# A change to a kernel

A Trainium2 kernel in raw Bass. Each change is traced through the code before it is run; then its result is given, and at the end why.

## The inputs

From the reference program:

~~~python
D_MODEL = 1024
BATCH = 1
SEQ = 256
DEPTH = 1
N_MIXERS = 2
RMS_EPS = 1e-6
GN_EPS = 1e-6
NEG_INF = -1e30
NSA_HEADS = 16
NSA_HEAD_DIM = 64
NSA_KV_GROUPS = 4
NSA_Q_PER_GROUP = NSA_HEADS // NSA_KV_GROUPS
NSA_WIDTH = NSA_HEADS * NSA_HEAD_DIM
NSA_KV_WIDTH = NSA_KV_GROUPS * NSA_HEAD_DIM
CMP_BLOCK = 32
CMP_STRIDE = 16
CMP_HIDDEN = 256
SLC_BLOCK = 64
SLC_TOPN = 16
SLC_Q_BLOCK = 32
WIN_SIZE = 512
WIN_Q_BLOCK = 128
FORCED_SCORE = 1e3
NSA_PROJ = NSA_WIDTH + 6 * NSA_KV_WIDTH + 3 * NSA_HEADS + 3 * NSA_WIDTH
REL_BUCKETS = 32
REL_MAX_DIST = 128
RET_HEADS = 4
RET_QK_DIM = 256
RET_V_DIM = 512
RET_QK_WIDTH = RET_HEADS * RET_QK_DIM
RET_WIDTH = RET_HEADS * RET_V_DIM
RET_CHUNK = 128
ROPE_BASE = 10000.0
RET_PROJ = 2 * RET_QK_WIDTH + 2 * RET_WIDTH
DEPTH_2 = 2
D_MIX = D_MODEL
SB_WIDTH = D_MIX // 2
CONV_WIDTH = D_MIX - SB_WIDTH
SB_HEAD_DIM = 64
SB_HEADS = SB_WIDTH // SB_HEAD_DIM
CONV_K = 3
Q_BLOCK = 128
D_FF = 7 * D_MODEL // 2
N_EXPERTS = 8
TOP_K = 2
def setup_inputs(seed=0):
    out = dict(first_inputs(seed))
    for name, value in second_inputs(seed + 1).items():
        if name != "x":
            out[name + "_2"] = value
    return out
def setup_inputs(seed=0):
    import zlib
    import numpy as np
    out = dict(_drawn_inputs(seed))
    spreads = {}
    factors = {'q_norm_g_2': 5.585,
     'k_norm_g_2': 4.736,
     'conv_b_2': 3.216,
     'attn_out_g_2': 2.892,
     'ple_norm_g_2': 81.075,
     'conv_out_g_2': 3.533,
     'ffn_norm_g_2': 4.069}
    for name, (base, spread) in spreads.items():
        noise = np.random.default_rng([zlib.crc32(name.encode()), seed]).standard_normal(out[name].shape)
        drawn = base * np.exp(spread * noise) if base else spread * noise
        out[name] = __import__('jax').numpy.asarray(drawn.astype(out[name].dtype))
    for name, factor in factors.items():
        out[name] = (out[name] * factor).astype(out[name].dtype)
    return out
~~~

## The kernel

This version passes the check below. Parts that the changes do not touch are left out, as marked.

~~~python
from contextlib import ExitStack
import numpy as np
import concourse.bass as bass
from concourse import mybir
F32 = mybir.dt.float32
F32R = mybir.dt.float32r
I32 = mybir.dt.int32
U32 = mybir.dt.uint32
ALU = mybir.AluOpType
ACT = mybir.ActivationFunctionType
AX = mybir.AxisListType.X
P = 128
S = 256
NT = S // P
D = 1024
KD = D // P
NB = 512
KU = 4
NH, DH, NG = 16, 64, 4
RG = NH // NG
KV0, G0, Z0 = NH * DH, NH * DH + 6 * NG * DH, NH * DH + 6 * NG * DH + 3 * NH
# ... lines 22 to 27 stand in the diff
LREV = 384
SHIFTS = 3
SH = 8
FF = 3584
# ... lines 32 to 35 left out
SPL = 3
AHEAD = SPL - 1
UNITS_ROUND = 2 * NFB * 2 + FF // (KU * P) * 2
# ... lines 39 to 50 left out
def weight_units():
    def block(m, c0, n=NB, kt=KD):
        return [(m, k, min(KU, kt - k), c0, n) for k in range(0, kt, KU)]
    def ffn(w1, w3, w2):
        out = []
        for b in range(NFB):
            out += block(w1, b * NB) + block(w3, b * NB)
        for k in range(0, FF // P, KU):
# ... lines 59 to 69 stand in the diff
    def mix(i):
        out = []
        for b in range(6):
            out += block(("w_in_2", i), b * NB)
        return out + [(("w_o_2", i), k, KU, c, NB) for k in (KU, 0) for c in (0, NB)]
    def ple(i):
        gate = [block(("ple_gate_w_2", i), c) for c in (0, NB)]
        proj = [block(("ple_proj_w_2", i), c, kt=2) for c in (0, NB)]
        return sum(proj + gate if i else [gate[0], proj[0], gate[1], proj[1]], [])
    before = nsa + mix(0) + ffn("dense_w1_2", "dense_w3_2", "dense_w2_2") + ple(0) + mix(1)
# ... lines 80 to 86 stand in the diff
        at += n
    out["ple1"] = out["ffn1"]
    return out
def build(nc, t, out):
# ... lines 91 to 97 stand in the diff
        nblk += n
# ... lines 99 to 109 stand in the diff
    last_ple_end = [1, 2, 4, 6]
    for j in range(4):
        block_end[B["ple0"] + j] = U["ple0"] + ple_end[j]
    before, per_round, after = weight_units()
    assert len(before) == U["ffn1"] and len(per_round) == UNITS_ROUND
    with ExitStack() as ctx:
        def sb(name, shape, dt=F32, scope=ctx):
            return scope.enter_context(nc.sbuf_tensor(name, shape, dt))
        def fill(name, used, scope=ctx):
# ... lines 119 to 123 left out
        whi = sb("whi", [P, SPL, KU * NB], F32R)
        wlo = sb("wlo", [P, SPL, KU * NB], F32R)
# ... lines 126 to 128 left out
        xh, xl = xx[:, :, 0, :], xx[:, :, 1, :]
# ... lines 130 to 134 left out
        ident, ntri, nones, negm, stri, ones, place_ = (part("square")[:, i * P:(i + 1) * P] for i in range(7))
# ... lines 136 to 142 left out
        st = sb("st", [P, 64])
        epst = sb("epst", [P, 1])
        nround = sb("nround", [1, 1], I32)
        fill("common_end", 256 + 32 + 32)
# ... lines 147 to 155 stand in the diff
            vs = sb("vs", [P, 2, NT, NG * DH], scope=nsa)
            cbias = sb("cbias", [P, NT, NH, NC_], scope=nsa)
            cmpw = sb("cmpw", [P, CB + 6 * DH], scope=nsa)
            pos2 = cmpw[:, 0:CB].rearrange("p (a m) -> p a m", a=2)
            w2k = cmpw[:, CB:CB + 4 * DH].rearrange("p (j s d) -> p j s d", j=2, s=2)
            w2v = cmpw[:, CB + 4 * DH:].rearrange("p (j d) -> p j d", j=2)
            kcT = sb("kcT", [P, NG * NC_], scope=nsa)
            gate = sb("gate", [P, NT, 3 * NH], scope=nsa)
            cst = sb("cst", [P, 3, NT * NH], scope=nsa)
            grow = sb("grow", [P, NT, NH], scope=nsa)
            ast_ = sb("ast", [P, 16, 3, RG], scope=nsa)
            fill("nsa_end", 4 * (NT * NH * NC_ + CB + 6 * DH + NG * NC_ + NT * 3 * NH + 3 * NT * NH + NT * NH
                                 + 16 * 3 * RG) + 16, scope=nsa)
            with ExitStack() as early:
                with ExitStack() as a:
                    oh = sb("oh", [SHIFTS * (NBUCK + 1), 512 + LREV + SHIFTS * NH], scope=a)
# ... lines 172 to 186 stand in the diff
                ob = sb("ob", [P, NT, D], scope=late)
                sg = sb("sg", [P, 2, RG, S], scope=late)
                pT = sb("pT", [P, 2, RG, NT, P], scope=late)
                zt = sb("zt", [P, NT, NB], scope=late)
# ... lines 191 to 249 left out
        ps = ctx.enter_context(nc.psum_tensor("ps", [P, 8, NB], F32))
# ... lines 251 to 254 left out
        def sem(name, each_round=0):
            per[name] = each_round
            return ctx.enter_context(nc.semaphore(name))
        unit_loaded = [sem(f"unit_loaded{s}", 16 * UNITS_ROUND // RAW) for s in range(RAW)]
        high_done, low_done, half_used = (sem(n, 2 * UNITS_ROUND) for n in ("high_done", "low_done", "half_used"))
        banks_free = [sem(f"banks_free{i}", BLOCKS_ROUND // 2) for i in range(2)]
# ... lines 261 to 299 left out
        q_turned = sem("q_turned")
# ... lines 301 to 327 left out
        window_high = sem("window_high")
        hc_turned = sem("hc_turned")
        rev_stored = sem("rev_stored")
        kcvc_product = sem("kcvc_product")
        cmp_scores = sem("cmp_scores")
# ... lines 333 to 341 left out
        z_done = sem("z_done")
# ... lines 343 to 366 left out
        con_loaded = sem("con_loaded")
        cmp_loaded = sem("cmp_loaded")
        oh_loaded = sem("oh_loaded")
        rev_ready = sem("rev_ready")
        xl_done = sem("xl_done")
        qT_done = sem("qT_done")
# ... lines 373 to 378 stand in the diff
        pT_done = sem("pT_done")
        yl_done = sem("yl_done")
        qk_normed = sem("qk_normed")
# ... lines 382 to 387 left out
        class Prog:
# ... lines 389 to 393 left out
            def through(self, b):
                end = block_end[b] if not (self.post and b >= B["ple1"]) else U["ple1"] + last_ple_end[b - B["ple1"]]
                return self.at(half_used, 2 * end)
            def freed(self, b):
                count = len([x for x in range(b % 2, b + 1, 2) if x not in z_blocks])
# ... lines 399 to 404 stand in the diff
        def dense_out(T, half):
            return ps[:, 2 * half + T, :]
        spread_place = ps[:, pair(B["ffn0"] + 1), 0:S]
# ... lines 408 to 422 left out
        def factor(T):
            return st[:, 8 + T:9 + T]
# ... lines 425 to 433 left out
        def _(sp):
# ... lines 435 to 440 left out
            def load(u, unit, e=None):
                n = unit[2] * unit[4]
                s = u % RAW
                if u >= RAW:
                    sp.wait_ge(low_done, g.at(low_done, 2 * (u - RAW + 1)))
                src = t["w_moe"][bass.ds(e, 1), u - U["ffn1"], :, 0:n].rearrange("a p n -> p (a n)") \
                    if e is not None else t["w_fixed"][u if not g.post else u - U["ple1"] + len(before), :, 0:n]
                sp.dma_start(raw[:, s, 0:n], src).then_inc(unit_loaded[s], 16)
# ... lines 449 to 496 left out
        @block_.gpsimd
        def _(pool):
            def small(semaphore, dst, src):
# ... lines 500 to 505 stand in the diff
            pool.wait_ge(rev_ready, 1)
            pool.dma_start(bias_dram, revb[:].unsqueeze(1).broadcast_to([NH, P, LREV])).then_inc(rev_stored, 16)
            pool.wait_ge(rev_stored, 16)
            pool.wait_ge(window_low, 1)
            pool.dma_start(bias[:], bass.AP(tensor=bias_dram.tensor, offset=P - 1,
                                            ap=[[LREV - 1, P], [P * LREV, NH], [1, S]])).then_inc(bias_loaded, 16)
            pool.wait_ge(o_evac, 1)
            small(postg_loaded, postg[:], t["post_norm_gain"][0:1].broadcast_to([P, D]))
            for i in range(2):
                pool.wait_ge(mixl_done, 2 * i + 2)
                small(p_loaded, pt_in[:], t["pt"][i])
                if i == 0:
# ... lines 518 to 520 left out
                    pool.dma_start(tokens_dram.rearrange("a p d -> p a d"),
                                   zeros[:].unsqueeze(1).broadcast_to([P, 2 * NE + 1, D])).then_inc(rows_cleared, 16)
# ... lines 523 to 553 left out
            pool.tensor_tensor(h[:], h[:], y_low[:], ALU.add).then_inc(low_added, 1)
# ... lines 555 to 559 left out
        def _(act):
            g = Prog()
            def step(ins):
                g.n += 1
                ins.then_inc(act_step, 1)
                act.wait_ge(act_step, g.n)
            AC = nc.scalar.activation
            def split_to(u, then=None):
                while g.split <= u:
                    v = g.split
                    n = unit_columns(v, g.post)
                    act.wait_ge(unit_loaded[v % RAW], g.at(unit_loaded[v % RAW], 16 * (v // RAW + 1)))
                    for half in range(2):
                        if v >= SPL:
                            last = half if unit_columns(v - SPL, g.post) == n else 1
                            act.wait_ge(half_used, g.at(half_used, 2 * (v - SPL) + last + 1))
                        c = slice(half * n // 2, (half + 1) * n // 2)
                        if then and half and v == u:
                            then()
                        AC(whi[:, v % SPL, c], raw[:, v % RAW, c], ACT.Copy).then_inc(high_done, 1)
                    g.split += 1
# ... lines 581 to 600 left out
            def start_router(u):
# ... lines 602 to 605 left out
                AC(p_high_1[:], pt_in[:], ACT.Copy).then_inc(ph_done, 1)
                split_to(u + 1)
                for half in range(2):
                    b = B["o1"] + 2 + half
                    c = slice(half * NB, (half + 1) * NB)
                    for T in range(NT):
                        if half and T == 0:
                            act.wait_ge(h_row, 1)
                        else:
                            act.wait_ge(banks_free[b % 2], g.freed(b))
# ... lines 616 to 641 left out
            def flat(x):
                return x.rearrange("p a n -> p (a n)")
            def evac(b, dst, src=None, func=ACT.Copy):
                act.wait_ge(half_used, g.through(b))
                AC(dst, both(b) if src is None else src, func).then_inc(banks_free[b % 2], 1)
            def evac_scaled(b, k, dst, n=NB, func=ACT.Copy):
                act.wait_ge(half_used, g.through(b))
                act.wait_ge(factor_done, k + 1)
                for T in range(NT):
                    ins = AC(dst[:, T], ps[:, pair(b) + T, 0:n], func, scale=factor(T))
                ins.then_inc(banks_free[b % 2], 1)
            act.wait_ge(first_gain_loaded, 16)
            for half in range(2):
                act.wait_ge(xt_loaded[half], 16)
                for q in range(2):
                    for j in tiles(half, q):
# ... lines 658 to 670 stand in the diff
            for T in range(NT):
                for s in range(2):
# ... lines 673 to 685 stand in the diff
                    for s in range(2):
                        AC(kd[:, i, T, :, s, :], ps[:, pair(b) + T, 0:NG * DH].rearrange("p (g d) -> p g d", d=DH),
# ... lines 688 to 717 stand in the diff
            def att(i):
                if 1 <= i < 16:
                    k = i - 1
# ... lines 721 to 724 left out
                    src = ps[:, 4 + 2 * (k % 2):6 + 2 * (k % 2), :].rearrange(
                        "p b (r t n) -> p (b r) t n", r=2, t=NT)
                    AC(pT[:, k % 2, :, 0:T + 1, :], src[:, :, 0:T + 1, :], ACT.Copy).then_inc(pT_done, 1)
# ... lines 728 to 754 left out
            for i in range(2):
# ... lines 756 to 762 left out
                act.wait_ge(half_used, g.through(b))
# ... lines 764 to 774 left out
            def copy_part(b, dst, free, n):
                act.wait_ge(half_used, g.through(b))
# ... lines 777 to 780 left out
            def dense():
                ub, bb = U["ffn0"], B["ffn0"]
                for f in range(NFB):
                    split_to(ub + 4 * f + 1 + AHEAD)
                    if f == 0:
                        act.wait_ge(factor_spread, 2)
                        AC(dense_cols, spread_place, ACT.Copy).then_inc(factor_copied, 1)
# ... lines 788 to 797 left out
            def expert(last_extra):
                ub, bb, fb = U["ffn1"], B["ffn1"], NFB
                def turn(f):
                    act.wait_ge(hidden_turned, g.at(hidden_turned, f + 1))
                    AC(mTh[:, f * KU:(f + 1) * KU, :], ps[:, 6 + f % 2, :].rearrange("p (k n) -> p k n", k=KU),
                       ACT.Copy).then_inc(hidden_high, 1)
# ... lines 804 to 822 left out
            def mix(i):
# ... lines 824 to 886 left out
                for j in range(2):
                    ins = AC(xh[:, mix_tile(2 + j), :].rearrange("p (t n) -> p t n", t=NT), pv_place(j), ACT.Copy,
                             scale=ogain[:, i, 2 + j:3 + j])
# ... lines 890 to 950 left out
        def _(dve):
            g = Prog()
            def step(ins):
                g.n += 1
                ins.then_inc(dve_step, 1)
                dve.wait_ge(dve_step, g.n)
            V = nc.vector
            def split_to(u):
                while g.split <= u:
                    v = g.split
                    n = unit_columns(v, g.post)
                    for half in range(2):
                        dve.wait_ge(high_done, g.at(high_done, 2 * v + half + 1))
                        c = slice(half * n // 2, (half + 1) * n // 2)
                        V.tensor_tensor(wlo[:, v % SPL, c], raw[:, v % RAW, c], whi[:, v % SPL, c].bitcast(F32),
                                        ALU.subtract).then_inc(low_done, 1)
                    g.split += 1
            def split_half():
                v, half = g.split, g.half
                c = slice(half * KU * NB // 2, (half + 1) * KU * NB // 2)
                dve.wait_ge(high_done, 2 * v + half + 1)
                V.tensor_tensor(wlo[:, v % SPL, c], raw[:, v % RAW, c], whi[:, v % SPL, c].bitcast(F32),
                                ALU.subtract).then_inc(low_done, 1)
                g.split, g.half = v + half, 1 - half
            def invert_root(k):
                dve.wait_ge(root_done, k + 1)
                V.reciprocal(st[:, 8:10], st[:, 2:4]).then_inc(factor_done, 1)
# ... lines 978 to 990 left out
            for half in range(2):
                for q in range(2):
                    dve.wait_ge(xh_done, normed(0, half, q))
                    for j in tiles(half, q):
                        ins = V.scalar_tensor_tensor(out=xl[:, j, :], in0=xt[:, j, :], scalar=gains[:, 0, j:j + 1],
# ... lines 996 to 1012 stand in the diff
                    q = slice(s * DH, (s + 1) * DH)
                    src = ps[q, 4 + 2 * kv:6 + 2 * kv, :].rearrange("p b n -> p (b n)")
# ... lines 1015 to 1032 stand in the diff
                    ins = V.tensor_copy(
                        hcR[:, half, j, :].rearrange("p (g r c) -> p g r c", g=2, r=RG),
# ... lines 1035 to 1050 stand in the diff
                    ps[:, 4 + j, 0:NT * 8 * NC_].rearrange("p (t i c) -> p t i c", t=NT, i=8),
                    cbias[:].rearrange("p t (i j) c -> p j t i c", j=2)[:, j], ALU.add)
            step(ins)
            lcv = lc[:].rearrange("p t h c -> p (t h) c")
            step(V.tensor_reduce(cst[:, 0, :], lcv, AX, ALU.max))
# ... lines 1056 to 1062 stand in the diff
            step(V.reciprocal(cst[:, 2, :], cst[:, 1, :]))
# ... lines 1064 to 1074 stand in the diff
                        src.rearrange("p (h d) -> p h d", d=DH),
# ... lines 1076 to 1082 stand in the diff
                    T, half = (i // 2) % 2, (i // 4) % 2
                    grp = 2 * half + i % 2
                    nk = (T + 1) * P
                    dve.wait_ge(scores_done, i + 1)
# ... lines 1087 to 1102 left out
                if i >= 2 and (i - 2) % 2:
# ... lines 1104 to 1114 left out
                    V.tensor_tensor(
                        ob[:, T, half * NB:(half + 1) * NB].rearrange("p (h d) -> p h d", d=DH),
                        ps[:, 2 + (k // 2) % 2, :].rearrange("p (h d) -> p h d", d=DH),
                        gs.unsqueeze(2).broadcast_to([P, 8, DH]), ALU.mult).then_inc(o_evac, 1)
            def z_product(n):
                br, half = n // 2, n % 2
                dve.wait_ge(z_done, n + 1)
                dve.wait_ge(o_evac, max(1, 2 * (n - 1) + 1))
                c = slice(half * NB, (half + 1) * NB)
                if br == 0:
                    V.tensor_tensor(y[:, :, c], zt[:], ob[:, :, c], ALU.mult).then_inc(z_used, 1)
                else:
                    step(V.tensor_tensor(ob[:, :, c], zt[:], ob[:, :, c], ALU.mult))
                    V.tensor_tensor(y[:, :, c], y[:, :, c], ob[:, :, c], ALU.add).then_inc(z_used, 1)
                dve.wait_ge(z_used, n + 1)
            def y_low_part(half):
                dve.wait_ge(yh_done, half + 1)
                V.tensor_tensor(xl[:, half * KU:(half + 1) * KU, :],
                                ps[:, 4 + 2 * half:6 + 2 * half, :].rearrange("p b (k n) -> p (b k) n", n=S),
                                xh[:, half * KU:(half + 1) * KU, :].bitcast(F32),
# ... lines 1135 to 1141 stand in the diff
                elif kind == "y":
                    z_product(i)
                elif kind == "z" and i < 23:
# ... lines 1145 to 1152 left out
            for i in range(2):
# ... lines 1154 to 1156 left out
                dve.wait_ge(half_used, g.through(b))
# ... lines 1158 to 1162 left out
                if i == 0:
                    dve.wait_ge(post_squares, 2)
                    V.tensor_scalar(st[:, 4:6], st[:, 4:6], 1.0 / D, EPS, ALU.mult, ALU.add).then_inc(post_summed, 1)
            dve.wait_ge(post_product, 2)
            for b in (B["nsa_out"], B["nsa_out"] + 1):
                dve.wait_ge(banks_free[b % 2], g.freed(b))
# ... lines 1169 to 1177 left out
            def dense():
                ub, bb = U["ffn0"], B["ffn0"]
                cols = dense_cols.unsqueeze(1).broadcast_to([P, 4, S])
# ... lines 1181 to 1185 left out
                def low(f):
                    dve.wait_ge(hidden_high, f + 1)
                    V.tensor_tensor(hTl[:, f * KU:(f + 1) * KU, :], hidden,
                                    hTh[:, f * KU:(f + 1) * KU, :].bitcast(F32), ALU.subtract).then_inc(hidden_low, 1)
                for f in range(NFB):
# ... lines 1191 to 1194 left out
                    dve.wait_ge(half_used, g.through(b))
# ... lines 1196 to 1200 left out
                    dve.wait_ge(banks_free[b % 2], g.freed(b))
                    V.tensor_tensor(gate_, gate_, cols, ALU.mult).then_inc(gate_scaled, 1)
# ... lines 1203 to 1207 left out
                    dve.wait_ge(half_used, g.through(b))
# ... lines 1209 to 1226 left out
            def expert(extra):
                ub, bb = U["ffn1"], B["ffn1"]
                def turn(f):
                    dve.wait_ge(hidden_high, g.at(hidden_high, NFB + f + 1))
                    k = slice(f * KU, (f + 1) * KU)
                    V.tensor_tensor(mTl[:, k, :], ps[:, 6 + f % 2, :].rearrange("p (k n) -> p k n", k=KU),
                                    mTh[:, k, :].bitcast(F32), ALU.subtract).then_inc(hidden_low, 1)
# ... lines 1234 to 1526 left out
        def _(pe):
            g = Prog()
            mm = nc.tensor.matmul
            def turn(dst, src, idn=None):
                return nc.tensor.transpose(dst, src, ident if idn is None else idn)
            def split_view(u, nk, n):
                s = u % SPL
                return (whi[:, s, 0:nk * n].rearrange("p (k n) -> p k n", k=nk),
                        wlo[:, s, 0:nk * n].rearrange("p (k n) -> p k n", k=nk))
            def products(u, nk, n, hi, lo, k0, outs, first, last, middle=None, halves=(0, 1), norm=None):
                wh, wl = split_view(u, nk, n)
                for half in halves:
                    if half and middle:
                        middle()
                    ks = range(half * nk // 2, (half + 1) * nk // 2)
# ... lines 1542 to 1565 left out
                    pe.wait_ge(low_done, g.at(low_done, 2 * u + half + 1))
# ... lines 1567 to 1569 left out
                    ins.then_inc(half_used, 1)
            def tile_of(x):
                return lambda k, T: x[:, k, T * P:(T + 1) * P]
            def block(u, b, hi, lo, kt=KD, n=NB, nt=NT, units=None, norm=None, between=None):
                bank = pair(b)
                outs = [ps[:, bank + T, 0:n] for T in range(nt)]
                start_block(b)
                ku = units or KU
                nu = -(-kt // ku)
                for i in range(nu):
                    if i and between:
                        between()
                    products(u + i, min(ku, kt - i * ku), n, hi, lo, i * ku, outs, i == 0, i == nu - 1,
                             (lambda: turn_rows(norm, 1)) if norm and i == 0 else None, norm=norm)
            def start_block(b):
                back = b - 2 if b - 2 not in z_blocks else B["z"] - (2 if (b - B["z"]) % 2 == 0 else 1)
                if back >= 0:
                    pe.wait_ge(banks_free[back % 2], g.freed(back))
# ... lines 1588 to 1593 left out
            def turn_rows(k, half):
                if k in (2, 5):
# ... lines 1596 to 1598 left out
                    else:
                        pe.wait_ge(banks_free[b % 2], g.freed(b))
# ... lines 1601 to 1611 left out
                for j, T in pairs:
                    if (k, half, j, T) == (5, 1, KU, 1):
                        pe.wait_ge(banks_free[b % 2], g.freed(b))
# ... lines 1615 to 1622 left out
            for T in range(NT):
                for c in range(0, NC_, SHIFTS):
                    i0 = 256 + P * T - CS * c - (CB - 1)
                    o = (T * NC_ + c) * NH
                    ins = mm(ps[:, 5, o:o + SHIFTS * NH], oh[:, i0:i0 + P], tabx[:], start=True, stop=True)
# ... lines 1628 to 1638 stand in the diff
                               kc2[:, T, a].rearrange("p s d -> p (s d)"))
            ins.then_inc(kc_turned, 1)
            block(U["q"] + 2, B["q"] + 1, *X)
            block(U["kv_s"], B["kv_s"], *X)
            pe.wait_ge(banks_free[(B["q"]) % 2], g.freed(B["q"]))
# ... lines 1644 to 1651 stand in the diff
            for i in range(2):
                for a in range(NG):
                    for T in range(NT):
# ... lines 1655 to 1715 stand in the diff
                    k = i - 2
# ... lines 1717 to 1722 stand in the diff
                        o = ps[:, 2 + (k // 2) % 2, (k % 2) * RG * DH + r * DH:(k % 2) * RG * DH + (r + 1) * DH]
                        rr = (r % 2) * 2 + r // 2
                        for kt in range(T + 1):
# ... lines 1726 to 1764 left out
            for k in range(2):
                for i in range(2):
                    if k == 0:
                        if i == 0:
                            pe.wait_ge(z_done, 6)
# ... lines 1770 to 1775 left out
            def unit_T(u, b, v, norm=None):
                if v == 0:
                    start_block(b)
                wh, wl = split_view(u, KU, NB)
                for half in range(2):
                    if norm is not None and v == 0 and half:
                        turn_rows(norm, 1)
                    ks = range(half * KU // 2, (half + 1) * KU // 2)
                    pe.wait_ge(high_done, g.at(high_done, 2 * u + half + 1))
# ... lines 1785 to 1823 left out
            def wide_unit(u, b, v):
                if v == 0:
                    start_block(b)
                wh, wl = split_view(u, KU, NB)
                for half in range(2):
                    ks = range(half * KU // 2, (half + 1) * KU // 2)
# ... lines 1830 to 2004 left out
            def last_ple():
# ... lines 2006 to 2016 left out
                for T in range(NT):
                    o, rows = ps[:, pair(b) + T, :], slice(T * P, (T + 1) * P)
                    for u in (ub + 4, ub + 5):
                        wh, wl = split_view(u, KU, NB)
                        pe.wait_ge(high_done, g.at(high_done, 2 * u + 2))
# ... lines 2022 to 2025 left out
                        pe.wait_ge(low_done, g.at(low_done, 2 * u + 2))
# ... lines 2027 to 2035 left out
            pe.wait_ge(high_done, 2 * U["ffn1"] + 2)
# ... lines 2037 to 2048 left out
            pe.wait_ge(banks_free[(B["o1"] + 2) % 2], g.freed(B["o1"] + 2))
            pe.wait_ge(banks_free[(B["o1"] + 3) % 2], g.freed(B["o1"] + 3))
# ... lines 2051 to 2080 left out
            g.r = rounds
            g.post = True
            last_ple()
# ... lines 2084 to 2089 stand in the diff
        if _slot % 4 == 3:
            NSA_ORDER.append(("s", 2 + _slot // 4))
        NSA_ORDER.append(("z", 8 + _slot))
# ... lines 2093 to 2120 left out
    before, per_round, after = weight_units()
# ... lines 2122 to 2130 left out
def packed_cmp(given):
    pos = [given[n][0].reshape(CB // 2, 2 * DH).T for n in ("nsa_cmp_k_pos", "nsa_cmp_v_pos")]
    w2k = given["nsa_cmp_k_w2"][0].reshape(2, P, DH)
    w2v = given["nsa_cmp_v_w2"][0].reshape(2, P, DH)
# ... lines 2135 to 2198 left out
~~~

## The check

Each version is built for the chip and then run in the instruction-level simulator with its race detector on. The run must end, and the outputs must be finite and agree with the reference within bounds. A version can fail by a data race, a semaphore race, a deadlock, NaN or inf, wrong values, a read of memory that it has not written, or a refusal by the build. The simulator fills memory that was never written with NaN and refuses most reads of bytes that still belong to an earlier tile.

## Change 1, to the kernel above

~~~diff
--- before.py
+++ after.py
@@ -22,6 +22,7 @@
 CB, CS = 32, 16
 NC_ = (S - CB) // CS + 1
 HC = 256
+CW = 64
 NBUCK, MAXD = 32, 128
 SC = DH ** -0.5
 MASKED = -1e30 / SC
@@ -59,11 +60,12 @@
             out += [(w2, k, KU, 0, NB), (w2, k, KU, NB, NB)]
         return out
     nsa = block("nsa_w_in", KV0)
+    nsa += [("nsa_w_in", 0, KD, G0, 3 * NH)]
     nsa += block("nsa_w_in", 0) + block("nsa_w_in", NB)
-    nsa += block("nsa_w_in", KV0 + NB) + block("nsa_w_in", KV0 + 2 * NB)
-    nsa += [("nsa_w_in", 0, KD, G0, 3 * NH)]
-    nsa += [("nsa_cmp_k_w1", 0, 8, 0, HC), ("nsa_cmp_k_w1", 8, 8, 0, HC)]
-    nsa += [("nsa_cmp_v_w1", 0, 8, 0, HC), ("nsa_cmp_v_w1", 8, 8, 0, HC)]
+    nsa += block("nsa_w_in", KV0 + NB)
+    window, compress = block("nsa_w_in", KV0 + 2 * NB), [(m, k, 8, 0, HC) for m in ("nsa_cmp_k_w1", "nsa_cmp_v_w1")
+                                                         for k in (0, 8)]
+    nsa += [window[0], compress[0], window[1]] + compress[1:]
     for b in range(6):
         nsa += block("nsa_w_in", Z0 + b * NB)
     nsa += [("nsa_w_out", k, KU, c, NB) for k in (0, KU) for c in (0, NB)]
@@ -80,7 +82,7 @@
     return before, ffn("moe_w1_2", "moe_w3_2", "moe_w2_2"), ple(1)
 def first_unit_of():
     at, out = 0, {}
-    for name, n in (("kv_c", 2), ("q", 4), ("kv_s", 2), ("kv_w", 2), ("gate", 1), ("cmp", 4), ("z", 12),
+    for name, n in (("kv_c", 2), ("gate", 1), ("q", 4), ("kv_s", 2), ("kv_w_cmp", 6), ("z", 12),
                     ("nsa_out", 4), ("in0", 12), ("o0", 4), ("ffn0", UNITS_ROUND), ("ple0", 6), ("in1", 12),
                     ("o1", 4), ("ffn1", UNITS_ROUND)):
         out[name] = at
@@ -91,7 +93,7 @@
     U = first_unit_of()
     B = {}
     nblk = 0
-    for name, n in (("kv_c", 1), ("q", 2), ("kv_s", 1), ("kv_w", 1), ("gate", 1), ("cmp", 2), ("z", 6),
+    for name, n in (("kv_c", 1), ("q", 2), ("kv_s", 1), ("kv_w", 1), ("cmp", 1), ("z", 6),
                     ("nsa_out", 2), ("in0", 6), ("o0", 4), ("ffn0", BLOCKS_ROUND), ("ple0", 4),
                     ("in1", 6), ("o1", 4), ("ffn1", BLOCKS_ROUND)):
         B[name] = nblk
@@ -99,11 +101,14 @@
     z_blocks = range(B["z"], B["z"] + 6)
     B["ple1"] = B["ffn1"]
     block_end = {}
-    for name, n, units in (("kv_c", 1, 2), ("q", 2, 2), ("kv_s", 1, 2), ("kv_w", 1, 2), ("gate", 1, 1),
-                           ("cmp", 2, 2), ("z", 6, 2), ("nsa_out", 2, 2), ("in0", 6, 2), ("o0", 4, 1),
+    for name, n, units in (("kv_c", 1, 2), ("q", 2, 2), ("kv_s", 1, 2), ("z", 6, 2), ("nsa_out", 2, 2), ("in0", 6, 2), ("o0", 4, 1),
                            ("ffn0", BLOCKS_ROUND, 2), ("in1", 6, 2), ("o1", 4, 1), ("ffn1", BLOCKS_ROUND, 2)):
         for j in range(n):
             block_end[B[name] + j] = U[name] + (j + 1) * units
+    kv_w_units = (U["kv_w_cmp"], U["kv_w_cmp"] + 2)
+    cmp_units = (U["kv_w_cmp"] + 1, U["kv_w_cmp"] + 3, U["kv_w_cmp"] + 4, U["kv_w_cmp"] + 5)
+    block_end[B["kv_w"]] = kv_w_units[1] + 1
+    block_end[B["cmp"]] = cmp_units[3] + 1
     for j in range(2):
         block_end[B["nsa_out"] + j] = U["nsa_out"] + 3 + j
     ple_end = [2, 3, 5, 6]
@@ -147,9 +152,7 @@
         with ExitStack() as nsa:
             with ExitStack() as a:
                 kc2 = sb("kc2", [P, NT, 2 * NG, 2, DH], scope=a)
-                XW = 2 * (CB // 2) * NG * NC_
-                XT = XW + P - NG * NC_
-                xw = sb("xw", [P, XT], scope=a)
+                xw = sb("xw", [P, CB, CW], scope=a)
             bias = sb("bias", [P, NH, S], scope=nsa)
             qT = sb("qT", [P, NH // 2, S], scope=nsa)
             kT = sb("kT", [P, 2, NG, S], scope=nsa)
@@ -172,15 +175,16 @@
                     tabx = oh[:, 512 + LREV:]
                     revb = sb("revb", [NH, LREV], scope=a)
                     kd = sb("kd", [P, 2, NT, NG, 2, DH], scope=a)
-                    xwh = sb("xwh", [P, XT], F32R, scope=a)
-                    xwl = sb("xwl", [P, XT], F32R, scope=a)
+                    xwc = sb("xwc", [P, CB, 2 * CW], F32R, scope=a)
                 with ExitStack() as a:
-                    hc = sb("hc", [NG * NC_, 2, HC], scope=a)
+                    hc = sb("hc", [P, 2, HC], scope=a)
                     hcT = sb("hcT", [P, 2, 2, NG * NC_], scope=a)
                     hcR = sb("hcR", [P, 2, 2, 8 * NC_], scope=a)
                     vcb = sb("vcb", [8 * NC_, 2, 8, DH], scope=a)
                     lcT = sb("lcT", [8 * NC_, 2 * NT, P], scope=a)
                     lc = sb("lc", [P, NT, NH, NC_], scope=a)
+            gateT = hc[0:3 * NH, 0, :]
+            fold = cst[:].rearrange("p a n -> p (a n)")[:, 0:NG * NC_]
             y = tok
             xt = tok[:].rearrange("p t (k n) -> p (t k) n", n=S)
             with ExitStack() as late:
@@ -373,6 +377,12 @@
         window_low = sem("window_low")
         kT_done = sem("kT_done")
         hcT_done = sem("hcT_done")
+        hcT_made = sem("hcT_made")
+        fold_set = sem("fold_set")
+        gate_pad_set = sem("gate_pad_set")
+        gate_turned = sem("gate_turned")
+        gate_copied = sem("gate_copied")
+        gate_ready = sem("gate_ready")
         kcT_done = sem("kcT_done")
         lcT_done = sem("lcT_done")
         vcb_done = sem("vcb_done")
@@ -399,6 +409,10 @@
                 return self.at(banks_free[b % 2], count)
         def pair(b):
             return 2 * (b % 2)
+        def cmp_out_bank(a):
+            return (4, 5, 7, 6)[a]
+        def z_bank(n):
+            return 2 if n == 1 else 0
         dense_diag, dense_cols = tok[:, 0, 0:S], tok[:, 0, S:2 * S]
         def wide(b):
             return 4 * ((b - B["ffn0"]) % 2)
@@ -500,6 +514,8 @@
                 pool.dma_start(dst, src).then_inc(semaphore, 16)
             small(oh_loaded, oh[:], t["c_onehot"])
             pool.memset(epst[:], EPS).then_inc(eps_set, 1)
+            pool.memset(whi[:, U["gate"] % SPL, KD * 3 * NH:KD * 3 * NH + P - 3 * NH], 0.0).then_inc(gate_pad_set, 1)
+            pool.memset(wlo[:, U["gate"] % SPL, KD * 3 * NH:KD * 3 * NH + P - 3 * NH], 0.0).then_inc(gate_pad_set, 1)
             pool.wait_ge(unit_loaded[1], 16)
             small(con_loaded, con[:, FIRST:], t["small"][:, FIRST:])
             small(cmp_loaded, cmpw[:], t["c_cmp"])
@@ -658,13 +674,13 @@
                         ins = AC(xh[:, j, :], xt[:, j, :], ACT.Copy, scale=gains[:, 0, j:j + 1])
                     ins.then_inc(xh_done, 1)
                 split_to(half)
-            split_to(U["q"])
+            split_to(U["gate"])
             act.wait_ge(eps_set, 1)
             act.wait_ge(x_loaded, 16)
             root(0)
             act.wait_ge(tab_product, 1)
             AC(revb[:], ps[0:NH, 4, 0:LREV], ACT.Copy).then_inc(rev_ready, 1)
-            split_to(U["q"] + 1)
+            split_to(U["q"])
             b = B["kv_c"]
             act.wait_ge(half_used, g.through(b))
             act.wait_ge(factor_done, 1)
@@ -673,13 +689,17 @@
                     ins = AC(kc2[:, T, :, s, :], ps[:, pair(b) + T, :].rearrange("p (g d) -> p g d", d=DH), ACT.Copy,
                              scale=factor(T))
             ins.then_inc(banks_free[b % 2], 1)
+            split_to(U["q"] + 2)
+            act.wait_ge(gate_turned, 1)
+            for T in range(NT):
+                ins = AC(gate[:, T], ps[:, 7, T * 3 * NH:(T + 1) * 3 * NH], ACT.Sigmoid, scale=factor(T))
+            ins.then_inc(gate_ready, 1)
             for i in range(2):
                 split_to(U["q"] + 2 * i + 3)
                 evac_scaled(B["q"] + i, 0, tok[:, :, i * NB:(i + 1) * NB])
             act.wait_ge(windows_done, 1)
-            AC(xwh[:], xw[:], ACT.Copy).then_inc(window_high, 1)
-            for i in range(2):
-                split_to(U["kv_s"] + 2 * i + 3)
+            AC(xwc[:, :, 0:CW], xw[:], ACT.Copy).then_inc(window_high, 1)
+            def evac_kv(i):
                 b = B["kv_s"] + i
                 act.wait_ge(half_used, g.through(b))
                 for T in range(NT):
@@ -688,30 +708,31 @@
                            ACT.Copy, scale=factor(T))
                     ins = AC(vs[:, i, T, :], ps[:, pair(b) + T, NG * DH:NB], ACT.Copy, scale=factor(T))
                 ins.then_inc(banks_free[b % 2], 1)
-                if i == 0:
-                    act.wait_ge(q_turned, 1)
-                    AC(flat(qT[:]), flat(ps[:, 4:8, :]), ACT.Copy).then_inc(qT_done, 1)
-            split_to(U["gate"] + 2)
-            b = B["gate"]
-            evac_scaled(b, 0, gate, 3 * NH, ACT.Sigmoid)
+            split_to(cmp_units[0])
+            evac_kv(0)
+            act.wait_ge(q_turned, 1)
+            AC(flat(qT[:]), flat(ps[:, 4:8, :]), ACT.Copy).then_inc(qT_done, 1)
+            split_to(cmp_units[3])
+            evac_kv(1)
+            split_to(U["z"])
+            AC(st[:, 60:61], epst[:, 0:1], ACT.Silu)
+            evac(B["cmp"], hc[:], ps[:, pair(B["cmp"]):pair(B["cmp"]) + 2, 0:HC])
+            act.wait_ge(hc_turned, 1)
+            AC(hcT[:].rearrange("p a j n -> p (a j n)"), ps[:, 2, 0:4 * NG * NC_], ACT.Silu).then_inc(hcT_made, 1)
             act.wait_ge(k_turned, 1)
             AC(kT[:].rearrange("p a g n -> p (a g n)"), flat(ps[:, 4:8, :]), ACT.Copy).then_inc(kT_done, 1)
-            for kv in range(2):
-                split_to(U["cmp"] + 2 * kv + 3)
-                b = B["cmp"] + kv
-                evac(b, hc[:, kv, :], ps[0:NG * NC_, pair(b), 0:HC], ACT.Silu)
-            split_to(U["z"] + 2)
+            split_to(U["z"] + 3)
             act.wait_ge(cmp_logits, 1)
             AC(lc[:], lc[:], ACT.Exp, scale=SC).then_inc(cmp_exp, 1)
-            split_to(U["z"] + 3)
             def z_silu(n):
                 b = B["z"] + n
                 act.wait_ge(half_used, g.through(b))
                 if n:
                     act.wait_ge(z_used, n)
                 for T in range(NT):
-                    ins = AC(zt[:, T, :], ps[:, T, :], ACT.Silu, scale=factor(T))
+                    ins = AC(zt[:, T, :], ps[:, z_bank(n) + T, :], ACT.Silu, scale=factor(T))
                 ins.then_inc(z_done, 1)
+            split_to(U["z"] + 4)
             z_silu(0)
             split_to(U["z"] + 5)
             z_silu(1)
@@ -996,17 +1017,21 @@
                                                      in1=xh[:, j, :].bitcast(F32), op0=ALU.mult, op1=ALU.subtract)
                     ins.then_inc(xl_done, 1)
                 split_to(half)
+            split_to(U["gate"])
+            invert_root(0)
             split_to(U["q"])
-            invert_root(0)
-            split_to(U["q"] + 1)
             dve.wait_ge(tab_product, 2)
             V.tensor_copy(cbias[:].rearrange("p t h c -> p t c h"),
                           ps[:, 5, 0:NT * NC_ * NH].rearrange("p (t c h) -> p t c h", t=NT, c=NC_))\
                 .then_inc(cbias_done, 1)
             dve.wait_ge(cbias_done, 1)
-            split_to(U["q"] + 5)
-            V.memset(xw[:, XW:XT], 0.0)
+            dve.wait_ge(half_used, 2 * (U["gate"] + 1))
+            V.tensor_copy(gateT, ps[0:3 * NH, 6, 0:S]).then_inc(gate_copied, 1)
+            split_to(U["kv_s"] + 1)
+            V.memset(xw[:, :, NG * NC_:CW], 0.0)
             dve.wait_ge(kc_turned, 1)
+            dve.wait_ge(con_loaded, 16)
+            V.tensor_tensor(fold, ident[:, 0:NG * NC_], ident[:, CW:CW + NG * NC_], ALU.add).then_inc(fold_set, 1)
             dve.wait_ge(cmp_loaded, 16)
             for kv in range(2):
                 for s in range(2):
@@ -1015,18 +1040,17 @@
                     src = src.rearrange("p (g c m s) -> p s m g c", g=NG, m=CS // 2, s=2)
                     for half in range(2):
                         ins = V.tensor_tensor(
-                            xw[q, 0:XW].rearrange("p (v m g c) -> p v m g c", v=2, m=CB // 2, g=NG)
-                            [:, kv, 8 * half:8 * half + 8],
+                            xw[q, kv * CB // 2 + 8 * half:kv * CB // 2 + 8 * half + 8, 0:NG * NC_]
+                            .rearrange("p m (g c) -> p m g c", g=NG),
                             src[:, s, :, :, half:half + NC_],
                             pos2[q, kv, 8 * half:8 * half + 8].unsqueeze(2).unsqueeze(3)
                             .broadcast_to([DH, 8, NG, NC_]), ALU.add)
             ins.then_inc(windows_done, 1)
             dve.wait_ge(window_high, 1)
-            V.tensor_tensor(xwl[:], xw[:], xwh[:].bitcast(F32), ALU.subtract).then_inc(window_low, 1)
-            split_to(U["kv_w"] + 3)
-            split_to(U["cmp"] + 3 + 2)
-            dve.wait_ge(hc_turned, 1)
-            step(V.tensor_copy(hcT[:].rearrange("p a j n -> p (a j n)"), ps[:, 4, 0:4 * NG * NC_]))
+            V.tensor_tensor(xwc[:, :, CW:2 * CW], xw[:], xwc[:, :, 0:CW].bitcast(F32), ALU.subtract)\
+                .then_inc(window_low, 1)
+            split_to(U["z"])
+            dve.wait_ge(hcT_made, 1)
             dve.wait_ge(rev_stored, 16)
             for half in range(2):
                 for j in range(2):
@@ -1035,16 +1059,16 @@
                         hcT[:, 1, j, 2 * half * NC_:(2 * half + 2) * NC_].rearrange("p (g c) -> p g c", g=2)
                         .unsqueeze(2).broadcast_to([P, 2, RG, NC_]))
             ins.then_inc(hcT_done, 1)
-            split_to(U["z"] + 2)
             dve.wait_ge(kcvc_product, 1)
-            V.tensor_copy(kcT[:], ps[:, 5, 0:NG * NC_]).then_inc(kcT_done, 1)
+            V.tensor_copy(kcT[:], ps[:, 3, 0:NG * NC_]).then_inc(kcT_done, 1)
             for half in range(2):
                 ins = V.tensor_tensor(
-                    vcb[:, half], ps[0:8 * NC_, 6, half * DH:(half + 1) * DH].unsqueeze(1)
+                    vcb[:, half], ps[0:8 * NC_, 3, (half + 1) * DH:(half + 2) * DH].unsqueeze(1)
                     .broadcast_to([8 * NC_, 8, DH]),
                     bdiag[0:8 * NC_, :].unsqueeze(2).broadcast_to([8 * NC_, 8, DH]), ALU.mult)
             ins.then_inc(vcb_done, 1)
-            dve.wait_ge(cmp_scores, 1)
+            split_to(U["z"] + 3)
+            dve.wait_ge(cmp_scores, 2)
             for j in range(2):
                 ins = V.tensor_tensor(
                     lc[:].rearrange("p t (i j) c -> p j t i c", j=2)[:, j],
@@ -1056,7 +1080,6 @@
             step(V.tensor_scalar(cst[:, 0, :], cst[:, 0, :], MASKED / 16, None, ALU.max))
             V.tensor_tensor(lcv, lcv, cst[:, 0, :].unsqueeze(2).broadcast_to([P, NT * NH, NC_]), ALU.subtract)\
                 .then_inc(cmp_logits, 1)
-            split_to(U["z"] + 3)
             dve.wait_ge(cmp_exp, 1)
             step(V.tensor_reduce(cst[:, 1, :], lcv, AX, ALU.add))
             step(V.tensor_scalar(cst[:, 1, :], cst[:, 1, :], 1e-30, None, ALU.max))
@@ -1064,11 +1087,12 @@
             step(V.tensor_tensor(cst[:, 2, :].rearrange("p (t h) -> p t h", t=NT),
                                    cst[:, 2, :].rearrange("p (t h) -> p t h", t=NT), gate[:, :, 0:NH], ALU.mult))
             dve.wait_ge(lc_turned, 1)
-            V.tensor_copy(lcT[:], ps[0:8 * NC_, 4, :].rearrange("p (a n) -> p a n", n=P)).then_inc(lcT_done, 1)
+            V.tensor_copy(lcT[:], ps[0:8 * NC_, 6, :].rearrange("p (a n) -> p a n", n=P)).then_inc(lcT_done, 1)
+            split_to(U["z"] + 4)
             dve.wait_ge(cmp_out, 1)
             for half in range(2):
                 for T in range(NT):
-                    src = ps[:, [5, 6, 7, 2][half * 2 + T], :]
+                    src = ps[:, cmp_out_bank(half * 2 + T), :]
                     a0 = T * NH + half * 8
                     ins = V.tensor_tensor(
                         ob[:, T, half * NB:(half + 1) * NB].rearrange("p (h d) -> p h d", d=DH),
@@ -1076,7 +1100,6 @@
                         cst[:, 2, a0:a0 + 8].unsqueeze(2).broadcast_to([P, 8, DH]), ALU.mult)
             ins.then_inc(o_evac, 1)
             dve.wait_ge(o_evac, 1)
-            split_to(U["z"] + 4)
             dve.wait_ge(bias_loaded, 16)
             def att(i):
                 if i < 16:
@@ -1135,7 +1158,6 @@
                                 ALU.subtract).then_inc(yl_done, 1)
             z_product(0)
             split_to(U["z"] + 5)
-            z_product(1)
             for kind, i in NSA_ORDER:
                 if kind == "a":
                     att(i)
@@ -1628,11 +1650,29 @@
             ins.then_inc(tab_product, 1)
             X = (tile_of(xh), tile_of(xl))
             block(U["kv_c"], B["kv_c"], *X, norm=0)
-            block(U["q"], B["q"], *X)
+            wh, wl = (x[:, U["gate"] % SPL, :] for x in (whi, wlo))
+            pe.wait_ge(high_done, 2 * U["gate"] + 2)
+            pe.wait_ge(gate_pad_set, 2)
+            for k in range(KD):
+                cols = slice(k * 3 * NH, k * 3 * NH + P)
+                mm(ps[:, 6, 0:S], wh[:, cols], xh[:, k, :], start=k == 0, stop=False)
+                mm(ps[:, 6, 0:S], wh[:, cols], xl[:, k, :], start=False, stop=False)
+            pe.wait_ge(low_done, 2 * U["gate"] + 2)
+            for k in range(KD):
+                ins = mm(ps[:, 6, 0:S], wl[:, k * 3 * NH:k * 3 * NH + P], xh[:, k, :], start=False, stop=k == KD - 1)
+            ins.then_inc(half_used, 2)
+            def turn_gate():
+                pe.wait_ge(gate_copied, 1)
+                pe.wait_ge(con_loaded, 16)
+                for T in range(NT):
+                    ins = turn(ps[:, 7, T * 3 * NH:(T + 1) * 3 * NH], gateT[:, T * P:(T + 1) * P],
+                               ident[0:3 * NH, 0:3 * NH])
+                ins.then_inc(gate_turned, 1)
+            block(U["q"], B["q"], *X, between=turn_gate)
             pe.wait_ge(banks_free[(B["kv_c"]) % 2], g.freed(B["kv_c"]))
             pe.wait_ge(rev_ready, 1)
             pe.wait_ge(cbias_done, 1)
-            pe.wait_ge(con_loaded, 16)
+            pe.wait_ge(gate_ready, 1)
             for a in range(2 * NG):
                 for T in range(NT):
                     ins = turn(ps[:, 4 + a // 2, (a % 2) * S + T * P:(a % 2) * S + (T + 1) * P],
@@ -1644,8 +1684,29 @@
             pe.wait_ge(banks_free[(B["q"] + 1) % 2], g.freed(B["q"] + 1))
             pe.wait_ge(windows_done, 1)
             turn_all(tok).then_inc(q_turned, 1)
-            block(U["kv_w"], B["kv_w"], *X)
-            block(U["gate"], B["gate"], *X, n=3 * NH, units=KD)
+            def cmp_unit(n):
+                u, kv = cmp_units[n], n // 2
+                if n == 0:
+                    start_block(B["cmp"])
+                    pe.wait_ge(window_low, 1)
+                o = ps[:, pair(B["cmp"]) + kv, 0:HC]
+                wh, wl = split_view(u, 8, HC)
+                for half in range(2):
+                    ks = range(4 * half, 4 * half + 4)
+                    pe.wait_ge(high_done, 2 * u + half + 1)
+                    for k in ks:
+                        mm(o, xwc[:, 8 * n + k, :], wh[:, k, :], start=n % 2 == 0 and k == 0, stop=False)
+                    pe.wait_ge(low_done, 2 * u + half + 1)
+                    for k in ks:
+                        ins = mm(o, xwc[:, 8 * n + k, :], wl[:, k, :], start=False, stop=n % 2 == 1 and k == 7)
+                    ins.then_inc(half_used, 1)
+            b = B["kv_w"]
+            start_block(b)
+            for i in range(2):
+                products(kv_w_units[i], KU, NB, *X, i * KU, [ps[:, pair(b) + T, :] for T in range(NT)], i == 0, i == 1)
+                cmp_unit(i)
+            cmp_unit(2)
+            cmp_unit(3)
             pe.wait_ge(banks_free[(B["kv_s"]) % 2], g.freed(B["kv_s"]))
             pe.wait_ge(banks_free[(B["kv_w"]) % 2], g.freed(B["kv_w"]))
             pe.wait_ge(qT_done, 1)
@@ -1655,61 +1716,63 @@
                         ins = turn(ps[:, 4 + 2 * i + a // 2, (a % 2) * S + T * P:(a % 2) * S + (T + 1) * P],
                                    kd[:, i, T, a].rearrange("p s d -> p (s d)"))
             ins.then_inc(k_turned, 1)
-            pe.wait_ge(window_low, 1)
-            for kv in range(2):
-                def window(x, kv=kv):
-                    return lambda k, T: x[:, (kv * CB // 2 + k) * NG * NC_:(kv * CB // 2 + k) * NG * NC_ + P]
-                block(U["cmp"] + 2 * kv, B["cmp"] + kv, window(xwh), window(xwl), kt=CB // 2, n=HC, nt=1, units=8)
             pe.wait_ge(banks_free[(B["cmp"]) % 2], g.freed(B["cmp"]))
-            pe.wait_ge(banks_free[(B["cmp"] + 1) % 2], g.freed(B["cmp"] + 1))
-            pe.wait_ge(kT_done, 1)
+            pe.wait_ge(fold_set, 1)
             for kv in range(2):
                 for j in range(2):
                     o = (kv * 2 + j) * NG * NC_
-                    ins = turn(ps[:, 4, o:o + NG * NC_], hc[:, kv, j * P:(j + 1) * P],
-                               ident[0:NG * NC_, 0:NG * NC_])
+                    ins = mm(ps[:, 2, o:o + NG * NC_], hc[:, kv, j * P:(j + 1) * P], fold, start=True, stop=True)
             ins.then_inc(hc_turned, 1)
             def z_half(i):
-                if i % 4 == 0 and i:
-                    pe.wait_ge(z_done, i // 4)
+                n = i // 4
+                if i == 4:
+                    pe.wait_ge(kcT_done, 1)
+                    pe.wait_ge(vcb_done, 1)
+                elif i % 4 == 0 and i:
+                    pe.wait_ge(z_done, 1 if n == 2 else n)
                 u = i // 2
-                products(U["z"] + u, KU, NB, *X, (u % 2) * KU, [ps[:, T, :] for T in range(NT)], u % 2 == 0,
-                         u % 2 == 1, halves=(i % 2,))
-            z_half(0)
-            pe.wait_ge(hcT_done, 1)
-            for j in range(2):
-                mm(ps[:, 5, 0:NG * NC_], w2k[:, j].rearrange("p s d -> p (s d)"), hcT[:, 0, j, :],
-                   start=j == 0, stop=j == 1)
-            for half in range(2):
-                for j in range(2):
-                    ins = mm(ps[0:8 * NC_, 6, half * DH:(half + 1) * DH], hcR[:, half, j, :], w2v[:, j, :],
-                             start=j == 0, stop=j == 1)
-            ins.then_inc(kcvc_product, 1)
-            pe.wait_ge(kcT_done, 1)
-            for T in range(NT):
+                products(U["z"] + u, KU, NB, *X, (u % 2) * KU, [ps[:, z_bank(n) + T, :] for T in range(NT)],
+                         u % 2 == 0, u % 2 == 1, halves=(i % 2,))
+            def compressed_scores(T):
                 for hh in range(NH):
                     q = slice((hh % 2) * DH, (hh % 2 + 1) * DH)
                     o = (T * 8 + hh // 2) * NC_
                     ins = mm(ps[:, 4 + hh % 2, o:o + NC_], qT[q, hh // 2, T * P:(T + 1) * P],
                              kcT[q, (hh // RG) * NC_:(hh // RG + 1) * NC_], start=True, stop=True)
-            ins.then_inc(cmp_scores, 1)
-            for i in (1, 2, 3):
-                z_half(i)
+                ins.then_inc(cmp_scores, 1)
+            z_half(0)
+            pe.wait_ge(hcT_done, 1)
+            for j in range(2):
+                mm(ps[:, 3, 0:NG * NC_], w2k[:, j].rearrange("p s d -> p (s d)"), hcT[:, 0, j, :],
+                   start=j == 0, stop=j == 1)
+            for half in range(2):
+                for j in range(2):
+                    ins = mm(ps[0:8 * NC_, 3, (half + 1) * DH:(half + 2) * DH], hcR[:, half, j, :], w2v[:, j, :],
+                             start=j == 0, stop=j == 1)
+            ins.then_inc(kcvc_product, 1)
+            z_half(1)
+            pe.wait_ge(kT_done, 1)
+            pe.wait_ge(kcT_done, 1)
+            compressed_scores(0)
+            z_half(2)
+            compressed_scores(1)
+            z_half(3)
+            z_half(4)
             pe.wait_ge(cmp_exp, 1)
             for half in range(2):
                 for T in range(NT):
                     a = half * 2 + T
-                    ins = turn(ps[0:8 * NC_, 4, a * P:(a + 1) * P],
+                    ins = turn(ps[0:8 * NC_, 6, a * P:(a + 1) * P],
                                lc[:, T, half * 8:half * 8 + 8, :].rearrange("p h c -> p (h c)"))
             ins.then_inc(lc_turned, 1)
-            z_half(4)
+            z_half(5)
             pe.wait_ge(lcT_done, 1)
             pe.wait_ge(vcb_done, 1)
             for a in range(4):
-                ins = mm(ps[:, [5, 6, 7, 2][a], :], lcT[:, a, :], vcb[:, a // 2].rearrange("p h d -> p (h d)"),
+                ins = mm(ps[:, cmp_out_bank(a), :], lcT[:, a, :], vcb[:, a // 2].rearrange("p h d -> p (h d)"),
                          start=True, stop=True)
             ins.then_inc(cmp_out, 1)
-            for i in (5, 6, 7):
+            for i in (6, 7):
                 z_half(i)
             def att(i):
                 if i >= 2:
@@ -1717,6 +1780,8 @@
                     T, half, br = (k // 2) % 2, (k // 4) % 2, k // 8
                     grp = 2 * half + k % 2
                     pe.wait_ge(pT_done, k + 1)
+                    if k == 0:
+                        pe.wait_ge(z_done, 2)
                     if k % 2 == 0:
                         pe.wait_ge(o_evac, max(1, k // 2))
                     for r in range(RG):
@@ -2084,6 +2149,8 @@
 NSA_ORDER = []
 for _slot in range(18):
     NSA_ORDER.append(("a", _slot))
+    if _slot == 0:
+        NSA_ORDER.append(("y", 1))
     if _slot % 4 == 1 and _slot > 1:
         NSA_ORDER.append(("y", 2 + (_slot - 5) // 4))
     if _slot < 16:
~~~

### Trace

1. Hunks, in order.
   - CW = 64 is added.
   - Weight units are reordered: gate is unit 2, q is 3–6, kv_s is 7–8, kv_w/cmp are interleaved over 9–14, and z starts at 15.
   - Blocks become kv_c 0, q 1–2, kv_s 3, kv_w 4, cmp 5, z 6–11. `block_end` follows.
   - `xw` becomes [P,32,64] and `xwc` [P,32,128] replaces `xwh`/`xwl`. `hc` grows to 128 rows; `gateT` aliases `hc` and `fold` aliases `cst`.
   - Six semaphores are added.
   - Pool memsets pad columns of `whi`/`wlo`.
   - ACT gets new split points, the gate Sigmoid, `evac_kv`, and Silu on `hcT`.
   - DVE gets the gate copy, `fold`, and moved splits.
   - PE gets the gate product (bank 6), its turn (bank 7), `cmp_unit` (banks 2, 3), fold matmuls (bank 2), kc/vc products (bank 3), scores (4, 5), lc turn (6), cmp_out (4, 5, 7, 6), and z block 1 in banks 2–3.
   - NSA_ORDER gains ("y", 1).

2. Counts. The old total before z was 2+4+2+2+1+4 = 15; the new one is 2+1+4+2+6 = 15, so `U["z"]` and later units keep their places. `B["z"]` goes from 8 to 6, and parity is kept. For nsa_out block 12, `start_block`'s formula would give 6-2 = 4 (kv_w), since 12-2 = 10 is a z block; block 13 would give 5 (cmp). Each of blocks 0–5 has exactly one `banks_free` increment, three per parity. These agree.

3. Space and aliasing. `kc2` is 2*8*2*64*4 = 8192 bytes and `xw` is 32*64*4 = 8192, together 16384. `bias`, which shares them, is also 16384, so `qT` is not reached. The `bias` DMA waits `window_low`, after the last `xw` read. `xwc` is 16384 against 15904 before, a growth of 480 bytes. In the early region `oh` is 3776 bytes, `revb` ends at 5312, `kd` at 13504, `xwc` at 29888. `hc` takes 0–2048, inside `oh`.
   Can `gateT` overwrite `oh` while PE reads it? DVE waits `tab_product` 2 and then `half_used` 6, past the `oh` matmuls. `hcT` ends at 3008 and `hcR` at 4928, so `hcR` reaches `revb`; `dve.wait_ge(rev_stored, 16)` precedes it. `vcb`, `lcT` and `lc` lie over `kd`, whose turns PE issues before the products DVE waits on. `zt` (24576–28672) lies over `xwc`; `z_silu(0)` waits `half_used` 34, after the cmp units.

4. Gate padding. For k = 7 the stationary slice is columns 336–464; the unit fills 0–384 and the memsets fill 384–464. PE waits `gate_pad_set` 2 and `high_done`/`low_done` 6. Unit 5 overwrites slot 2: its size 2048 differs from 384, so `last` = 1 and ACT waits `half_used` 6, supplied by `ins.then_inc(half_used, 2)`. The surplus rows 48–127 of bank 6 are never read. The memset writes an F32R view of SBUF on GpSimd; the Trainium skill lists GpSimd memset and does not say anything against that dtype.

5. Gate path. DVE copies 48 rows of bank 6 to `gateT`; PE turns them into bank 7 between units 3 and 4; ACT waits `gate_turned`, applies Sigmoid with `factor(T)` after `factor_done` 1, and raises `gate_ready`. The later kc turns over banks 4–7 wait `rev_ready`, `cbias_done` and `gate_ready`; the bank 6 read is ordered through `gate_copied`. DVE's later read of `gate` follows `kc_turned`, which follows `gate_ready`. Does `turn_rows` run for norm 0 and use bank 6 or 7? No: the printed `block` passes it only `if norm and i == 0`, and 0 is falsy.

6. Deadlock through the first splits. ACT reaches unit 5 only after gate is used; gate needs `low_done` 6, which DVE gives at `split_to(U["gate"])`. PE unit 3 needs DVE's `split_to(U["q"])`, ahead of the gate copy. ACT splits 6 after unit 3, then 8 after unit 5; DVE is inside `split_to(8)` and supplies lows 4–8 meanwhile. ACT then waits `windows_done`, which needs `kc_turned`, issued before q block 1. No cycle appears.

7. Interleaved units. ACT `split_to(10)` needs unit 7. `evac_kv(0)` frees block 3, which `start_block(B["cmp"])` wants at unit 10. `split_to(13)` needs unit 10; `window_low` was raised before DVE's `split_to(15)`, so unit 10 runs. `evac_kv(1)` waits 24, unit 11's end. `split_to(15)` needs unit 12, which has no bank wait. This closes.

8. Compression values. `xwc[:, 8*n+k]` for n = 0..3 covers indices 0–31, matching `kv*16 + 8*half + m`. Rows 0–59 hold the high part and 64–123 the low; `xw` columns 60–63 are zeroed. `fold` is identity column n plus column n+64, so the matmul adds both halves and transposes. Silu moved after that sum, as it must. `fold` is written after `con_loaded` and read after `fold_set`; `cst` is rewritten only after `cmp_scores` 2, behind PE's fold matmuls.

9. Banks 2 and 3. The fold output takes 240 columns of bank 2; `hcT_made` then `hcT_done` order ACT's read. In bank 3 the three products have disjoint columns 0–60, 64–128, 128–192. Could a later `start` spoil an earlier result? The Trainium skill's PSUM page says `first_mm` clears bits and not data, and each group is finished before the next begins. `z_half(4)` enters banks 2–3 after `kcT_done` and `vcb_done`.

10. Banks 4–7. Scores wait `kT_done`, ACT's read of all four. The lc turn uses bank 6 while DVE may have read only 4 and 5. cmp_out in 4 and 5 follows `cmp_exp`, hence DVE's logits read; 6 follows `lcT_done`; 7 is idle. The left-out attention scores must wait for the cmp_out evacuation; the printed lines cannot show that wait, though bank 5 was already among those banks before the change.

11. z order. ACT splits 18 after unit 15, used at `z_half(1)`; DVE reaches `cmp_scores` 2 after that, and PE issues scores 1 after unit 16's first half, whose low comes in the same DVE split. ACT's exp, `split_to(19)` and `z_silu(0)` (34) follow `z_half(3)`. `z_half(8)` reuses banks 0–1 after `z_done` 1; n = 3 waits 3. Attention output in banks 2–3 waits `z_done` 2 at k = 0. `z_silu(1)` needs `z_used` 1, given by `z_product(0)` ahead of the loop. ("y", 1) follows att(0) and precedes the first later `ob` overwrite at i = 3; `z_silu(2)` comes at slot 3, after it. No cycle.

12. The dummy Silu writes `st[:, 60:61]` after `eps_set`. Other users of column 60 are not printed, and the named users sit in low columns.

13. Weighing. No fault follows from the printed lines. The riskiest new access is z block 1 in banks 2–3, shared with the compression results and attention output; `kcT_done`, `vcb_done` and `pe.wait_ge(z_done, 2)` close it. Remaining doubt is the early use of banks 6–7 and the F32R memset. The forecast is a pass.

Verdict before the run: it passes the check (chance of passing: 77 in 100).

### Result

The version was refused by the build.

~~~text
AssertionError: memset: ap has dtype dt.float32r, which MEMSET cannot write (the compiler back end fails NEFF generation with NCC_IXCG864, an ISA check); memset a float32 bitcast of the access pattern instead, ap.bitcast(dt.float32), which fills it with the constant's float32 bits (a float32r matmul truncates the low 12 mantissa bits of whatever the tile holds)
  line 2263, in kernel: build(nc, t, out)
  line 511, in build: @block_.gpsimd
  line 517, in _: pool.memset(whi[:, U["gate"] % SPL, KD * 3 * NH:KD * 3 * NH + P - 3 * NH], 0.0).then_inc(gate_pad_set, 1)
~~~

## Trying a fix

The message refuses a `pool.memset` whose access pattern has dtype float32r, which MEMSET cannot write; its traceback stops at the one that fills the pad of `whi`. `whi` and `wlo` are both allocated as F32R, and change 1 added a memset on each without a bitcast. The build stops at the first, so the second would be refused next. Step 4 saw the dtype and wrongly let it pass. The zeros are needed: for k = 7 the stationary slice is columns 336 to 464, while the unit fills only 0 to 384. A repair must therefore keep both memsets and their two increments, and write the same columns through a float32 view. The other printed memset that the change adds, on `xw`, already writes F32.

~~~diff
--- before.py
+++ after.py
@@ -515,6 +515,6 @@
             small(oh_loaded, oh[:], t["c_onehot"])
             pool.memset(epst[:], EPS).then_inc(eps_set, 1)
-            pool.memset(whi[:, U["gate"] % SPL, KD * 3 * NH:KD * 3 * NH + P - 3 * NH], 0.0).then_inc(gate_pad_set, 1)
-            pool.memset(wlo[:, U["gate"] % SPL, KD * 3 * NH:KD * 3 * NH + P - 3 * NH], 0.0).then_inc(gate_pad_set, 1)
+            pool.memset(whi[:, U["gate"] % SPL, KD * 3 * NH:KD * 3 * NH + P - 3 * NH].bitcast(F32), 0.0).then_inc(gate_pad_set, 1)
+            pool.memset(wlo[:, U["gate"] % SPL, KD * 3 * NH:KD * 3 * NH + P - 3 * NH].bitcast(F32), 0.0).then_inc(gate_pad_set, 1)
             pool.wait_ge(unit_loaded[1], 16)
             small(con_loaded, con[:, FIRST:], t["small"][:, FIRST:])
~~~

Both memsets now write float32, the same 80 columns, and zero is unchanged by float32r truncation. The code already uses `.bitcast(F32)` on `whi` slices. No count, space or wait changes: `gate_pad_set` still reaches 2. The refusal came while the Pool block was built, so faults in the other engines' streams may still be hidden, mainly in the early use of banks 6 and 7 and the new order of z products. A pass is likelier than not. Chance of passing: 75 in 100.

The patched version passed the check.

The run confirms that the build accepts both bitcast memsets and that the race detector and value check pass; the patched version was not run on a chip. The patch cures the fault for the check and gives up nothing of the change. Neither of the two changed lines was tried alone. The try's "must therefore keep both memsets" is too strict: the matmuls read the pad columns, which must then be written, only because the stationary slice is 128 columns wide, and these columns feed only rows 48 to 127 of bank 6, which the gate copy does not read. Another place to mend is the stationary slice: narrowing it to `3 * NH` columns would remove the need for pad zeros, but no run tested that.

## Why change 1 failed

MEMSET takes its dtype from the access pattern, and a slice of a float32r tile stays float32r unless it is bitcast. The rule comes from the build's message. Before the change the question did not arise: padding was zeroed in the float32 tile `xw`, and an ACT copy or a DVE subtract then wrote the float32r tiles.

On a chip. The build refuses this version, so no program exists and nothing reaches a chip.

The trace in hindsight. Step 4 met the deciding line and took the absence of a known objection for permission. The printed code gave a warning: the other printed memsets, on `epst` and `xw`, target float32 tiles, and `whi` and `wlo` are otherwise written by ACT copies and DVE subtraction. That marks the memset as a new kind of write, though the rule itself stands only in the message. Step 13 listed the memset as remaining doubt and still forecast a pass. Its other doubt, the early use of banks 6 and 7, was not borne out by the run of the patched version.

Step 7's "`split_to(13)` needs unit 10" names the wrong call: `cmp_units[3]` is `U["kv_w_cmp"] + 5`, which is 14, so the call is `split_to(14)` and needs unit 11. That unit has no bank wait of its own, so the order still closes. Step 11 puts ACT's exp after `z_half(3)`, but `cmp_logits` depends on `compressed_scores(1)`, which PE issues before `z_half(3)`; of the three items listed, `split_to(19)` and `z_silu(0)` wait on unit 16.

To carry over. When a change adds a memset on a slice of a tile declared float32r, check the dtype the operand carries: MEMSET refuses float32r, and a float32 bitcast of the same slice is accepted.
